# A change to a kernel

A Trainium2 kernel in raw Bass. Each change is traced through the code before it is run; then its result is given, and at the end why.

## The inputs

From the reference program:

~~~python
D_MODEL = 2048
BATCH = 1
SEQ = 256
DEPTH = 1
CHUNK = 64
EPS = 1e-6
S5_GROUPS = 32
S5_GROUP_DIM = 16
S5_WIDTH = S5_GROUPS * S5_GROUP_DIM
S5_STATE = 64
S5_DT_MIN = 1e-3
S5_DT_MAX = 1e-1
HG_HEADS = 6
HG_DK = 128
HG_DV = 128
HG_KEY_WIDTH = HG_HEADS * HG_DK
HG_WIDTH = HG_HEADS * HG_DV
ML_HEADS = 4
ML_DH = 192
ML_WIDTH = ML_HEADS * ML_DH
ML_CONV = 4
MIX_WIDTH = S5_WIDTH + HG_WIDTH + ML_WIDTH
N_BRANCH = 3
FFN_DIM = 5632
FFN_CONV = 3
IN_WIDTHS = (S5_WIDTH,
             HG_KEY_WIDTH, HG_KEY_WIDTH,
             HG_WIDTH, HG_WIDTH,
             ML_WIDTH, ML_WIDTH, ML_WIDTH,
             ML_HEADS, ML_HEADS,
             N_BRANCH * D_MODEL)
IN_TOTAL = 12040
_first_inputs = first_inputs
_narrow_inputs = first_inputs
MLA_HEADS = 8
Q_LORA = 512
KV_LORA = 512
QK_NOPE = 128
QK_ROPE = 64
V_DIM = 128
ROPE_THETA = 10000.0
Q_BLOCK = 128
DIL_HEADS = 8
DIL_DIM = 128
DIL_PATTERNS = ((128, 1), (512, 4), (2048, 16))
DIL_BLOCK = 64
N_BRANCH_2 = 2
def setup_inputs(seed=0):
    out = dict(first_inputs(seed))
    for name, value in second_inputs(seed + 1).items():
        if name != "x":
            out[name + "_2"] = value
    return out
def setup_inputs(seed=0):
    import zlib
    import numpy as np
    out = dict(_drawn_inputs(seed))
    spreads = {}
    factors = {'g_mix_2': 8.0,
     'b_gate_2': 8.0,
     'g_cq_2': 8.0,
     'w_uq_2': 8.0,
     'g_ckv_2': 8.0,
     'w_ukv_2': 6.286,
     'g_q_nope_2': 8.0,
     'g_q_rope_2': 8.0,
     'g_k_nope_2': 8.0,
     'g_k_rope_2': 8.0,
     'g_q_dil_2': 64.0,
     'g_k_dil_2': 64.0,
     'w_o_mla_2': 6.285,
     'g_ffn_2': 29.765}
    for name, (base, spread) in spreads.items():
        noise = np.random.default_rng([zlib.crc32(name.encode()), seed]).standard_normal(out[name].shape)
        drawn = base * np.exp(spread * noise) if base else spread * noise
        out[name] = __import__('jax').numpy.asarray(drawn.astype(out[name].dtype))
    for name, factor in factors.items():
        out[name] = (out[name] * factor).astype(out[name].dtype)
    return out
~~~

## The kernel

This version passes the check below. Parts that the changes do not touch are left out, as marked.

~~~python
from contextlib import ExitStack
import numpy as np
import concourse.bass as bass
from concourse import mybir
F32 = mybir.dt.float32
R32 = mybir.dt.float32r
I32 = mybir.dt.int32
ALU = mybir.AluOpType
ACT = mybir.ActivationFunctionType
AX = mybir.AxisListType
P = 128
T = 256
TB = T // P
D = 2048
KT = D // P
EPS = 1e-6
RING = 4
UNIT = KT * P
# ... lines 19 to 33 left out
SPLIT_UP = 34
# ... lines 35 to 41 left out
PI_IN = 3.1415925
VEC = [("mix_norm", 16), ("final_norm", 16), ("ffn_norm", 16), ("g_mix", 16), ("g_ffn", 16),
       ("b_gate", 32), ("ffn_conv", 4 * 88), ("ml_conv", 5 * 6), ("s5_d", 4), ("b_glu", 4), ("hg_lb", 6),
       ("hg_norm", 6), ("ml_norm", 6), ("g_cq", 4), ("g_ckv", 4), ("g_q_nope", 1), ("g_k_nope", 1),
       ("g_q_rope", 2), ("g_k_rope", 2), ("g_q_dil", 1), ("g_k_dil", 1), ("lam_re", 16), ("lam_im", 16),
       ("log_dt", 16), ("b_ig", 1), ("b_fg", 1)]
VAT, _n = {}, 0
for _name, _w in VEC:
    VAT[_name] = _n
    _n += _w
VCOLS = _n
U0, CX0, F0, O0, Q0, OG0 = 0, 4, 10, 16, 22, 28
M_TILES = 34
PIECES = []
for _h in range(ML):
    _j = 3 * (_h // 2)
    PIECES.append([(_j, 0, 128, 0), (_j + 1, 0, 64, 128)] if _h % 2 == 0
                  else [(_j + 1, 64, 128, 0), (_j + 2, 0, 128, 64)])
HEAD_ORDER = [8, 9, 10, 0, 11, 1, 12, 2, 13, 3, 14, 4, 15, 5, 6, 7]
# ... lines 61 to 66 stand in the diff
    return (2, c - 2 * KT) if c >= 2 * KT else ((1 if c < 20 else 0), c - KT)
def gate_tile(c):
    for first, last, at in ((0, 20, 62), (20, 38, 28), (38, 46, 82), (46, 48, 90)):
        if first <= c < last:
            return at + c - first
GATE_TILE = {gate_of(c): gate_tile(c) for c in range(GATES)}
WHOLE2 = 3
SPLIT2 = IN2 + GATES2 + TOKENS2
class Count:
    def __init__(self, sem):
        self.sem, self.base, self.i, self.per, self.k = sem, 0, None, 0, 0
    def add(self, n=1):
        self.k += n
    def value(self):
        if self.i is None or self.per == 0:
            return self.base + self.k
        return self.i * self.per + (self.base + self.k)
    def enter(self, i, per):
        self.base, self.k, self.i, self.per = self.base + self.k, 0, i, per
# ... lines 86 to 88 left out
class Units:
    def __init__(self, landed, rounded, lowered, consumed, drained):
        self.pos = 0
        self.landed, self.rounded, self.lowered, self.consumed, self.drained = (
            [Count(s) for s in sems] for sems in (landed, rounded, lowered, consumed, drained))
    def next(self, drained=True, split=False):
        s = self.pos % RING
        self.pos += 1
        self.landed[s].add(16)
        before, free = self.consumed[s].value(), self.drained[s].value()
        self.consumed[s].add()
        if split:
            self.rounded[s].add()
            self.lowered[s].add()
        if drained:
            self.drained[s].add()
        return s, self.landed[s].value(), before, self.consumed[s].value(), free
# ... lines 106 to 111 left out
    def leave(self, n):
        self.pos += (n - 1) * self.turns * RING
        for c in self.landed + self.rounded + self.lowered + self.consumed + self.drained:
            c.leave(n)
    def skip(self, n, drained=True, split=False):
        for _ in range(n):
            self.next(drained, split)
    def align(self, slot):
        while self.pos % RING != slot:
            self.pos += 1
    def token_flags(self, odd):
        return [(q < 2) == odd for q in range(RING)]
    def token_banks(self, odd):
        return [(self.pos + q) % RING for q, kept in enumerate(self.token_flags(odd)) if kept]
    def skip_tokens(self, groups, first=False):
        for g in range(groups):
            for kept in self.token_flags((g % 2 == 1) != first):
                self.next(kept, True)
    def all_drained(self):
        return [(c.sem, c.value()) for c in self.drained]
def build(nc, t, out):
    with ExitStack() as ctx:
        def sb(name, shape, dt=F32):
            return ctx.enter_context(nc.sbuf_tensor(name, shape, dt))
        def alias(name, base, shape, at=0, more=0):
# ... lines 137 to 142 stand in the diff
        vec = sb("vec", [P, VCOLS])
        cst = sb("cst", [P, 3, P])
        pick = sb("pick", [P, 3, 2 * HEADS - 1])
        w_if = sb("w_if", [P, KT, 32 + ML])
        ones = sb("ones", [P, P])
        acol = sb("acol", [P, TB, ML])
        lb = sb("lb", [P, 4, HG])
        s5c = sb("s5c", [P, 16, S5_STATES])
        s5p = sb("s5p", [P, S5_STEPS, 2, S5_STATES])
        small = sb("small", [P, 2, 8])
        xms = sb("xms", [P, T])
        xrs = sb("xrs", [P, T])
        xtmp = sb("xtmp", [P, T])
        sb("arena_pad", [P, -nc.sbuf_base % 128 // 4])
        ARENA = nc.sbuf_bytes_remaining // 4 // 16 * 16
        arena = sb("arena", [P, ARENA])
        arena_base = nc.sbuf_base - ARENA * 4
        def tiles(at, n):
            assert at + n * T <= ARENA, (at + n * T, ARENA)
            return arena[:, at:at + n * T].rearrange("p (k t) -> p k t", t=T)
        w_low = alias("w_low", ring_base, [P, RING, UNIT])
        w_high = alias("w_high", arena_base, [P, RING, UNIT], 94, W_SHIFT)
        mix_high, mix_low = (alias(f"mix_{n}", arena_base, [P, KT, T], a) for n, a in (("high", 46), ("low", 62)))
        in2_early = alias("in2_early", hT_base, [P, 8, 2, T])
        in2_mid = alias("in2_mid", arena_base, [P, 3, 2, T], 88)
        in2_next = alias("in2_next", arena_base, [P, 1, 2, T], 127)
        in2_late = alias("in2_late", arena_base, [P, KT - LATE, 2, T], 0)
        in2 = [part[:, k] for part, n in ((in2_early, 8), (in2_mid, 3), (in2_next, 1), (in2_late, KT - LATE))
               for k in range(n)]
        in2_high, in2_low = [x[:, 0] for x in in2], [x[:, 1] for x in in2]
        out_both = alias("out_both", arena_base, [P, 2, KT, T], 46)
        out_high, out_low = out_both[:, 0], out_both[:, 1]
# ... lines 175 to 183 stand in the diff
        ups = [part[:, k] for part in (up_early, up_late) for k in range(8)]
        acts_both = alias("acts_both", arena_base, [P, 2, FF_TILES, T], 0)
        acts_low, acts_high = acts_both[:, 0], acts_both[:, 1]
        MT = tiles(0, M_TILES)
        VN = arena[:, 34 * T:46 * T].rearrange("p (b h c) -> p b h c", b=TB, c=P)
        W = 94 * T
        CONV, CA, QH, KH = tiles(78 * T, 6), MT[:, CX0:CX0 + 6], tiles(W + 6 * T, 6), tiles(W + 12 * T, 6)
        rows = arena[0:ML, W + 18 * T:W + 24 * T].rearrange("p (k t) -> p k t", t=T)
        MB, TH = tiles(W + 24 * T, 4), tiles(W + 28 * T, 4)
        PM = arena[:, W:W + 6 * T].rearrange("p (h c) -> p h c", h=ML)
        HH, MSQ = CA, QH
        HK, HPR, HX1 = tiles(W, 6), tiles(W + 6 * T, 6), tiles(W + 12 * T, 6)
        HX0, HF, HQ = MT[:, CX0:CX0 + 6], MT[:, F0:F0 + 6], MT[:, Q0:Q0 + 6]
        PD = tiles(W + 18 * T, 6)
        PO = arena[:, W + 24 * T:W + 27 * T].rearrange("p (h c) -> p h c", h=HG)
        hmask = arena[:, W + 33 * T:W + 37 * T].bitcast(I32).rearrange("p (l c) -> p l c", l=8)
        HO, HSQ = HX1, HX0
        SR, SI = tiles(W, 4), tiles(W + 4 * T, 4)
# ... lines 202 to 204 left out
        s5_b, s5_c = arena[:, 12 * T:16 * T], arena[:, W + 12 * T:W + 16 * T]
        c_re, c_im, c_new, c_tmp = (arena[:, a * T:(a + 2) * T].rearrange("p (n c) -> p n c", c=S5_ROWS)
                                    for a in (106, 108, 102, 104))
        powers = arena[:, 90 * T:94 * T].rearrange("p (j n a) -> p j n a", j=4, a=S5_SIDE)
        ACTS = tiles(0, FF_TILES)
        cv = tiles(127 * T, 4)
        sum2, square2 = arena[:, 129 * T:130 * T], arena[:, 130 * T:131 * T]
        final_rs, mix2_rs = arena[:, 42 * T:43 * T], arena[:, 43 * T:44 * T]
        in2_rs = arena[:, 44 * T:45 * T]
        P2 = tiles(8 * T, 26)
        VD = arena[:, 34 * T:42 * T].rearrange("p (b h c) -> p b h c", b=TB, c=P)
# ... lines 216 to 218 left out
        VM = arena[:, 86 * T:94 * T].rearrange("p (b h c) -> p b h c", b=TB, c=P)
# ... lines 220 to 228 left out
        bank = [ctx.enter_context(nc.psum_tensor(f"bank{i}", [P, 2, T], F32)) for i in range(4)]
# ... lines 230 to 232 left out
        def sem(name):
            return ctx.enter_context(nc.semaphore(name))
# ... lines 235 to 238 left out
        drained = [sem(f"bank_drained{s}") for s in range(RING)]
# ... lines 240 to 248 left out
        norm_mean, norm_rooted, norm_done = sem("norm_mean"), sem("norm_rooted"), sem("norm_done")
        norm_rows, norm_spread = sem("norm_rows_ready"), sem("norm_rows_spread")
        conv_ready, conv_act, qk_ready = sem("ml_conv_ready"), sem("ml_conv_act"), sem("ml_qk_ready")
        if_summed, rows_abs, rows_log, rows_ready, rows_thr = (sem("ml_if_summed"), sem("ml_rows_abs"),
                                                               sem("ml_rows_log"), sem("ml_rows_ready"),
                                                               sem("ml_rows_threshold"))
        cast_done, cast_taken = sem("ml_broadcast_done"), sem("ml_broadcast_taken")
        ml_scored, ml_arg, ml_exp, ml_p = sem("ml_scored"), sem("ml_arg"), sem("ml_exp"), sem("ml_p")
        ml_den_taken = sem("ml_den_taken")
        ml_den, ml_rden, ml_num, ml_h = sem("ml_den"), sem("ml_rden"), sem("ml_num"), sem("ml_h")
        ml_done = sem("ml_done")
        hg_x, hg_scored, hg_taken, hg_out, hg_kept = (sem("hg_x"), sem("hg_scored"), sem("hg_taken"),
                                                      sem("hg_out"), sem("hg_kept"))
        hg_done = sem("hg_done")
        lb_arg, lb_exp = sem("hg_bound_arg"), sem("hg_bound_exp")
        s5_arg, s5_fn = sem("s5_arg"), sem("s5_function")
        s5_fed, s5_in, s5_states = sem("s5_fed"), sem("s5_input_turned"), sem("s5_states")
        s5_c_made = sem("s5_output_matrix_made")
        s5_pre, s5_gelu = sem("s5_pre"), sem("s5_gelu")
# ... lines 268 to 273 stand in the diff
        half_consumed = [sem(f"half_consumed{s}") for s in range(RING)]
        silu_pair, ff_done, conv_made = sem("silu_pair"), sem("ff_act_done"), sem("ff_conv_made")
        half_copied = sem("ff_low_half_copied")
        x_normed, gains_made = sem("x_normalised"), sem("mix2_gains_made")
        raw_squared2, raw_summed2 = sem("raw_squared_with_gain"), sem("raw_squares_with_gain_summed")
        merged_rounded, merged_lowered = sem("merged_rounded"), sem("merged_lowered")
        y_rounded, y_lowered = sem("y_rounded"), sem("y_lowered")
        y2_rounded, y2_lowered = sem("y2_rounded"), sem("y2_lowered")
        raw_rounded, raw_lowered = sem("raw_rounded"), sem("raw_lowered")
        raw_squared, raw_summed = sem("raw_squared"), sem("raw_squares_summed")
        acts_rounded, acts_lowered = sem("acts_rounded"), sem("acts_lowered")
        last_acts_lowered = sem("last_acts_lowered")
        down_drained = [sem(f"down_drained{b}") for b in range(2)]
        at_scored, at_max, at_exp, at_p = sem("at_scored"), sem("at_max"), sem("at_exp"), sem("at_p")
        at_turned, at_pt, at_out, at_kept = sem("at_turned"), sem("at_pt"), sem("at_out"), sem("at_kept")
        at_bias = sem("at_bias")
        in2_made, gate2_summed, gate2_done = sem("in2_made"), sem("gate2_summed"), sem("gate2_done")
        key_turned = sem("key_rope_turned")
        block = ctx.enter_context(nc.Block())
# ... lines 293 to 332 left out
        def _(sp):
# ... lines 334 to 365 left out
            halves = Units(half_landed, half_rounded, half_lowered, half_consumed, drained)
            def load_half(src, cols=HALF, after=None):
                s, _, before, _, _ = halves.next(False)
# ... lines 369 to 374 left out
            def load_gate(c):
                m, n = gate_of(c)
                for half in range(2):
                    load_half(t["w_gates"][KT * m + n][:, half * HALF:(half + 1) * HALF])
            for part in range(2):
                for half in range(2):
                    c = slice(half * 4 * ML_DH, (half + 1) * 4 * ML_DH)
# ... lines 382 to 390 left out
            for c in range(21, GATES - 1):
                load_gate(c)
            free = [c.value() for c in halves.consumed]
            load_gate(GATES - 1)
            free[2:] = [c.value() for c in halves.consumed[2:]]
            for half in range(2):
                load_half(t["w_glu"][0][:, half * HALF:(half + 1) * HALF])
            glu = [c.value() for c in halves.consumed[0:2]]
# ... lines 399 to 404 left out
            load_over(t["w_branch"][0], [(0, free[0]), (1, free[1])])
            load_over(t["w_branch"][1], [(2, free[2]), (3, free[3])])
            load_over(t["w_branch"][2], [(0, glu[0]), (1, glu[1])])
            load_over(t["w_branch"][3], [(2, free[2]), (3, free[3])])
# ... lines 409 to 436 left out
        def _(pe):
# ... lines 438 to 442 left out
            def mm(o, lhsT, rhs, first=True, last=True):
                return nc.tensor.matmul(o, lhsT, rhs, start=first, stop=last)
# ... lines 445 to 448 left out
            def unit(body):
                s, there, _, _, free = units.next()
                pe.wait_ge(landed[s], there)
                if not isinstance(free, int) or free > 0:
                    pe.wait_ge(drained[s], free)
                body(s).then_inc(consumed[s], 1)
            def unit_split(body, bank_used=True):
                s, _, _, _, free = units.next(split=True)
                pe.wait_ge(lowered[s], units.lowered[s].value())
                if bank_used and (not isinstance(free, int) or free > 0):
                    pe.wait_ge(drained[s], free)
# ... lines 460 to 580 left out
            def down(m):
                pe.wait_ge(acts_lowered, SPLIT_UP * (m + 1))
                with pe.Fori(0, 8) as i:
# ... lines 584 to 586 left out
                    for b in range(2):
                        pe.wait_ge(down_drained[b], down_free[b].value())
                        down_free[b].add()
# ... lines 590 to 610 left out
                    norm[0] += 1
                    pe.wait_ge(ones_set, 1)
                    pe.wait_ge(start_summed, 1)
                    for k in range(4):
                        last = mm(bank[RING][:, 1], ones[:], hT[:, k], k == 0, k == 3)
                    last.then_inc(norm_summed, 1)
            for j in range(RING):
                unit_split(project_split(mix_highs, mix_lows), bank_used=False)
            unit_split(project_split(mix_highs, mix_lows))
            pe.wait_ge(cst_landed, 48)
            pe.wait_ge(norm_done, 1)
            turn_factor(xrs)
            unit_split(project_split(mix_highs, mix_lows))
            for g in range(3):
                tokens(g % 2 == 1, mix_highs, mix_lows)
            rounds_split(6, project_split(mix_highs, mix_lows))
            pe.wait_ge(h_normed, KT)
            for k in range(KT):
# ... lines 629 to 655 stand in the diff
                if part:
                    pe.wait_ge(qk_ready, 1)
                for h in range(ML):
                    if h % 2 == 0:
                        s = take_half()
                    for o, q0, q1, e in PIECES[h]:
                        for n, (k, _, _, _) in enumerate(PIECES[h]):
                            c = (2 * (h % 2) + n) * ML_DH + e
                            last = mm(bank[4 + o // 2][q0:q1, o % 2], half_raw[:, s, c:c + q1 - q0], CA[:, k],
                                      n == 0, n == 1)
                    if h % 2:
                        last.then_inc(half_consumed[s], 1)
            pe.wait_ge(h_lowered, RING)
            gate()
            pe.wait_ge(rows_ready, 1)
            pe.wait_ge(qk_ready, 2)
            for b in range(TB):
                mm(bank[4][:, 0, b * ML:(b + 1) * ML], rows[:, 2, b * P:(b + 1) * P], ident[0:ML, 0:ML])
# ... lines 674 to 773 left out
            for c in range(GATES_FED, GATES):
# ... lines 775 to 779 left out
                for k in range(S5_TILES):
                    c = (f % 2 * S5_TILES + k) * P
                    last = mm(bank[4 + f // 2][:, f % 2], half_raw[:, s, c:c + P], GA[:, k], k == 0, k == 3)
                if f % 2:
                    last.then_inc(half_consumed[s], 1)
            y = [(u_high[:, k], y_low[:, U0 + k]) for k in range(4)]
            for m, at in enumerate((Q0, O0)):
                y += [(y_high[:, 6 * m + k], y_low[:, at + k]) for k in range(6)]
            def branch_parts(s, first):
                for o, lo, hi in ((bank[s][:, 1], 4, 10), (bank[RING + s][:, 0], 10, 16)):
                    if first and lo == 4:
                        pe.wait_ge(y_lowered, 2)
                    for k in range(lo, hi):
                        mm3(o, s, k, *y[k], k == lo, k == hi - 1)
            def branch_s5(s):
                for k in range(4):
                    last = mm3(bank[s][:, 0], s, k, *y[k], k == 0, k == 3)
                return last
            def branches(s):
# ... lines 799 to 804 stand in the diff
                if not isinstance(free, int) or free > 0:
                    pe.wait_ge(drained[s], free)
                branch_parts(s, j == 0)
                pair.append(s)
            pe.wait_ge(y_lowered, 3)
            for s in pair:
                branch_s5(s).then_inc(consumed[s], 1)
            for j in range(2):
                unit_split(branches)
            rounds_split(3, branches)
            merged_out(out_both)
            raw_unit(lambda waits: project_pairs(ups, waits))
            for j in range(3):
                unit_split(project_pairs(ups))
            rounds_split(21, project_pairs(ups))
            down(0)
            raw_unit(lambda waits: project_pairs(in2, waits), second=True)
            unit_split(project_pairs(in2))
            rounds_split(2, project_pairs(in2))
# ... lines 824 to 959 left out
        def _(act):
# ... lines 961 to 964 left out
            def link(ins):
                ins.then_inc(act_chain, 1)
                chain.add()
# ... lines 968 to 985 left out
            def round_weights(cols):
                s, there, _, _, _ = ahead.next(False, split=True)
                act.wait_ge(landed[s], there)
                A(w_high[:, s, 0:cols], ring[:, s, 0:cols], ACT.Copy).then_inc(rounded[s], 1)
# ... lines 990 to 995 left out
            def tokens(dst, g, split, factor=None, first=False):
# ... lines 997 to 1003 left out
                for b in range(TB):
                    A(dst[:, b, 4 * g:4 * g + 4].rearrange("p h c -> p (h c)"), bank_row[banks[b]],
                      ACT.Copy, scale=1.0 if factor is None else factor[:, b, 0:1]).then_inc(drained[banks[b]], 1)
            def round_merged(n, high, whole):
                s, _, _, _, free = units.next()
                act.wait_ge(drained[s], free + 1)
                A(high[:, n], whole[:, n], ACT.Copy).then_inc(merged_rounded, 1)
            def merge(high, whole, split):
                if not split:
                    ahead.skip(units.pos + KT - ahead.pos, False)
# ... lines 1014 to 1024 left out
            def round_raw(gain):
                norm[0] += 1
                def high(n):
                    s, _, _, _, free = units.next()
                    act.wait_ge(drained[s], free + 1)
                    A(ups[n][:, 0], xT[:, n], ACT.Copy, scale=v(gain, n)).then_inc(raw_rounded, 1)
# ... lines 1031 to 1038 left out
            def round_down_raw():
                def high(n):
                    A(in2_high[n], xT[:, n], ACT.Copy, scale=s5c[:, 0, n:n + 1]).then_inc(raw_rounded, 1)
# ... lines 1042 to 1078 left out
            for g in range(4):
                act.wait_ge(x_landed[g], 16)
                for k in range(4 * g, 4 * g + 4):
                    A(mix_high[:, k], xT[:, k], ACT.Copy, scale=v("mix_norm", k)).then_inc(start_rounded, 1)
# ... lines 1083 to 1092 left out
            for j in range(10):
                while ahead.pos <= j + AHEAD:
# ... lines 1095 to 1109 left out
            link(A(acol[:], bank[RING + 1][:, 1, 0:TB * ML].rearrange("p (b h) -> p b h", h=ML), ACT.Copy))
            for g in range(3):
                tokens(VN, g, True, acol)
            def apply(n, function):
                s, _, _, _, free = units.next()
                act.wait_ge(drained[s], free + 1)
                A(MT[:, n], MT[:, n], function).then_inc(mix_done, 1)
            def applied(at, n, function):
                with act.Fori(0, n) as i:
                    units.enter(i)
                    ahead.enter(i, drained=0, split=1)
                    for j in range(RING):
                        round_weights(UNIT)
                        apply(bass.ds(i * RING + (at + j), 1), function)
                units.leave(n)
                ahead.leave(n)
            applied(F0, 3, ACT.Sigmoid)
            applied(Q0, 2, ACT.Silu)
            for j in range(RING):
                if j < AHEAD:
# ... lines 1130 to 1144 stand in the diff
                    act.wait_ge(half_landed[s], there)
                    A(half_high[:, s], half_raw[:, s], ACT.Copy).then_inc(half_rounded[s], 1)
            act.wait_ge(conv_ready, 1)
            A(CA, CONV, ACT.Silu).then_inc(conv_act, 1)
            act.wait_ge(h_normed, KT)
            for q in range(RING):
                A(h_high[:, 4 * q:4 * q + 4], hT[:, 4 * q:4 * q + 4], ACT.Copy).then_inc(h_rounded, 1)
            act.wait_ge(rows_abs, 1)
            link(A(rows[:, 0], rows[:, 0], ACT.Exp, scale=-1.0))
            A(rows[:, 0], rows[:, 0], ACT.Ln, bias=1.0).then_inc(rows_log, 1)
            for n, (dst, scale) in enumerate(((QH, 1.0), (KH, ML_DH ** -0.5))):
                halves.next(False)
                s, _, _, there, _ = halves.next(False)
                act.wait_ge(half_consumed[s], there)
                for j in range(3):
                    last = A(dst[:, 2 * j:2 * j + 2], bank[4 + j][:], ACT.Copy, scale=scale)
                last.then_inc(qk_ready, 1)
                if n:
# ... lines 1163 to 1167 left out
            A(acol[:], bank[4][:, 0, 0:TB * ML].rearrange("p (b h) -> p b h", h=ML), ACT.Copy)
            for j in range(2):
                last = A(MB[:, 2 * j:2 * j + 2], bank[5 + j][:], ACT.Copy)
# ... lines 1171 to 1174 left out
            for j in range(2):
                last = A(TH[:, 2 * j:2 * j + 2], bank[5 + j][:], ACT.Copy)
# ... lines 1177 to 1195 left out
            for j in range(3):
                last = A(HO[:, 2 * j:2 * j + 2], bank[4 + j][:], ACT.Copy)
# ... lines 1198 to 1210 left out
            for m, at in enumerate((Q0, O0)):
                A(y_high[:, 6 * m:6 * m + 6], MT[:, at:at + 6], ACT.Copy).then_inc(y_rounded, 1)
# ... lines 1213 to 1216 left out
            for c in range(GATES_FED + 1, GATES - 1):
# ... lines 1218 to 1220 left out
            gate(GATES - 1)
            halves.next(False)
            s, _, _, there, _ = halves.next(False)
            act.wait_ge(half_consumed[s], there)
            for f in range(S5_TILES):
                last = A(MT[:, U0 + f], bank[4 + f // 2][:, f % 2], ACT.Sigmoid, bias=v("b_glu", f))
# ... lines 1227 to 1229 left out
            A(u_high[:], MT[:, U0:U0 + S5_TILES], ACT.Copy).then_inc(y_rounded, 1)
# ... lines 1231 to 1233 left out
            def round_act(n):
                A(acts_high[:, bass.ds(n, 1)], ACTS[:, bass.ds(n, 1)], ACT.Copy).then_inc(acts_rounded, 1)
            def copy_half():
                p = (units.pos - 1) % RING
# ... lines 1238 to 1240 left out
                A(xms[:], bank[s][:, 1], ACT.Copy).then_inc(half_copied, 1)
            def pair_round(i, cols, late, first=False):
                for j in range(2):
# ... lines 1244 to 1252 left out
                    convs.add()
# ... lines 1254 to 1256 left out
                    acts.add()
# ... lines 1258 to 1268 left out
            def feed_forward():
                half = SPLIT_UP // 2
                pair_round(0, [UNIT] * RING, (False, True), first=True)
                pair_rounds(1, half - 1, (True, True))
                pair_round(half, [UNIT] * RING, (True, False))
                pair_rounds(half + 1, 20 - half, (False, False))
                last = FF_TILES - 2
                pair_round(21, [UNIT] * 2 + [DOWN * P] * 2, (False, False))
                act.wait_ge(consumed[(units.pos - 1) % RING], units.consumed[(units.pos - 1) % RING].value())
                A(acts_high[:, SPLIT_UP:last], ACTS[:, SPLIT_UP:last], ACT.Copy).then_inc(acts_rounded, 1)
                act.wait_ge(ff_done, acts.value())
                A(acts_high[:, last:], ACTS[:, last:], ACT.Copy).then_inc(acts_rounded, 1)
# ... lines 1281 to 1291 left out
            for u in range(IN2 + GATES2):
# ... lines 1293 to 1295 left out
                if u == 14:
                    act.wait_ge(factor_turned, 2)
                    link(A(acol[:], bank[RING + 1][:, 1, 0:TB * ML].rearrange("p (b h) -> p b h", h=ML), ACT.Copy))
# ... lines 1299 to 1306 left out
                A(G2[:, g], G2[:, g], ACT.Sigmoid, bias=v("b_gate", g)).then_inc(gate2_done, 1)
# ... lines 1308 to 1322 left out
            def latent_drain(j, dst):
                s, _, _, there, _ = units.next()
                act.wait_ge(consumed[s], there)
                for half in range(2):
                    last = A(dst[half], bank[latent_banks(j) + half][:], ACT.Copy)
                last.then_inc(drained[s], 1)
            def four(x, j):
                return [x[:, 4 * j + 2 * half:4 * j + 2 * half + 2] for half in range(2)]
# ... lines 1331 to 1333 left out
            act.wait_ge(drained[(units.pos - 1) % RING], units.drained[(units.pos - 1) % RING].value())
# ... lines 1335 to 1338 left out
            act.wait_ge(drained[(units.pos - 1) % RING], units.drained[(units.pos - 1) % RING].value())
            act.wait_ge(drained[(units.pos - 2) % RING], units.drained[(units.pos - 2) % RING].value())
# ... lines 1341 to 1344 left out
            act.wait_ge(drained[(units.pos - 1) % RING], units.drained[(units.pos - 1) % RING].value())
            act.wait_ge(drained[(units.pos - 2) % RING], units.drained[(units.pos - 2) % RING].value())
# ... lines 1347 to 1352 left out
            def slope(d):
                A(BS[d % 2], band[:, 0:2], ACT.Copy, scale=SLOPES[d]).then_inc(at_bias, 1)
# ... lines 1355 to 1368 left out
            def keep(i):
# ... lines 1370 to 1372 left out
                A(high[:, h % HEADS], bank[OUTPUT][:, 0], ACT.Copy).then_inc(y2_rounded, 1)
                A(whole[:, h % HEADS], bank[OUTPUT][:, 0], ACT.Copy).then_inc(at_kept, 1)
# ... lines 1375 to 1378 left out
            ahead.skip(units.pos - ahead.pos, False)
            units.align(1)
            ahead.align(1)
            for i in range(2 * HEADS):
# ... lines 1383 to 1389 left out
                A(PS[i % 2], bank[TURNED][:], ACT.Copy).then_inc(at_pt, 1)
# ... lines 1391 to 1400 left out
        def _(dve):
# ... lines 1402 to 1405 left out
            M, ADD, SUB, MAX, MIN = ALU.mult, ALU.add, ALU.subtract, ALU.max, ALU.min
            def link(ins):
                ins.then_inc(dve_chain, 1)
                chain.add()
# ... lines 1410 to 1412 left out
            def tt(o, a, b, op=M):
                return V.tensor_tensor(o, a, b, op)
# ... lines 1415 to 1581 left out
            for u in range(MIX):
                while ahead.pos < min(MIX, max(u + AHEAD + 1, u // 2 + 6)):
# ... lines 1584 to 1592 left out
                if u == 3:
                    s5_angles_shifted()
                if u == 10:
                    hg_bounds()
                if u == 11:
                    s5_first_power()
                if 12 <= u < 20:
                    s5_power(u - 11) if u - 11 < S5_STEPS else s5_input_factors()
                if 20 <= u < 20 + ML_TILES:
                    last = ml_conv(u - 20)
                    if u == 19 + ML_TILES:
                        last.then_inc(conv_ready, 1)
                if 20 + ML_TILES <= u < 28 + ML_TILES:
                    s5_table((u - 20 - ML_TILES) // 4, (u - 20 - ML_TILES) % 4)
                if u >= MIX - KT:
                    k = u - (MIX - KT)
                    stt(hT[:, k], xT[:, k], v("mix_norm", k), xrs[:]).then_inc(h_normed, 1)
            drained_all()
# ... lines 1611 to 1617 stand in the diff
                    tt(half_low[:, s], half_raw[:, s], half_high[:, s].bitcast(F32), SUB).then_inc(half_lowered[s], 1)
            dve.wait_ge(if_summed, 1)
            link(V.tensor_scalar(rows[:, 2], bank[7][0:ML, 0], v("b_ig", 0, ML), None, ADD))
            link(V.tensor_scalar(rows[:, 3], bank[7][32:32 + ML, 0], v("b_fg", 0, ML), None, ADD))
            stt(rows[:, 0], rows[:, 3], -1.0, rows[:, 3], M, MAX).then_inc(rows_abs, 1)
            link(V.tensor_scalar(rows[:, 3], rows[:, 3], 0.0, None, MIN))
            for q in range(RING):
                k = slice(4 * q, 4 * q + 4)
                dve.wait_ge(h_rounded, q + 1)
                tt(h_low[:, k], hT[:, k], h_high[:, k].bitcast(F32), SUB).then_inc(h_lowered, 1)
            dve.wait_ge(rows_log, 1)
            link(tt(rows[:, 3], rows[:, 3], rows[:, 0], SUB))
            link(V.memset(rows[:, 4], 1.0))
            link(V.tensor_tensor_scan(rows[:, 1], rows[:, 4], rows[:, 3], 0.0, M, ADD))
            link(tt(rows[:, 2], rows[:, 2], rows[:, 1], SUB))
            link(V.tensor_tensor_scan(rows[:, 3], rows[:, 2], rows[:, 2], 0.0, MAX, MAX))
            tt(rows[:, 4], rows[:, 1], rows[:, 3], ADD).then_inc(rows_ready, 1)
            lower_gate()
# ... lines 1636 to 1690 left out
            def halves(ap, B):
                return ap.rearrange("p k t -> p (k t)").rearrange("p (n two b) -> p n two b", two=2, b=B)
            def meet(lvl):
                B = 1 << (lvl - 1)
# ... lines 1695 to 1697 left out
                x, q, k, pf, pr = (halves(a, B) for a in (X, HQ, HK, HF, HPR))
# ... lines 1699 to 1789 left out
                    V.tensor_tensor_scan(tmp_r[:, n], m, SR[:, n], 0.0, M, ADD)
                    last = V.tensor_tensor_scan(tmp_i[:, n], m, SI[:, n], 0.0, M, ADD)
                    if n == 1:
                        lower_gate()
                link(last)
                lower_gate()
                link(tt(SR, turn_c, tmp_r))
                link(tt(SI, turn_s, tmp_r))
                link(tt(tmp_r, turn_s, tmp_i))
                tt(tmp_i, turn_c, tmp_i).then_inc(s5_states, 1)
                dve.wait_ge(s5_states, f + 1)
                if f == 0:
                    s5_output_matrix(1)
                lower_gate()
            for c in range(GATES_FED, GATES):
                lower_gate()
                if c == GATES_FED + 1:
                    s5_kept(S5_TILES - 1)
            for m, at in enumerate((Q0, O0)):
# ... lines 1809 to 1816 stand in the diff
            lower_weights(UNIT)
            dve.wait_ge(y_rounded, 3)
            tt(y_low[:, U0:U0 + S5_TILES], MT[:, U0:U0 + S5_TILES], u_high[:].bitcast(F32), SUB).then_inc(y_lowered, 1)
            merges = [0]
            def merge(pair, third, high, low, split):
                base = merges[0]
                merges[0] += 1
                if not split:
                    ahead.skip(units.pos + KT - ahead.pos, False)
                def lower_merged(n):
                    dve.wait_ge(merged_rounded, KT * base + n + 1)
                    tt(low[:, n], out_sum[:, n], high[:, n].bitcast(F32), SUB).then_inc(merged_lowered, 1)
                for n in range(KT):
                    s, _, _, there, free = units.next()
                    if split or n >= KT - AHEAD:
                        lower_weights(UNIT)
                    if n > 1:
                        lower_merged(n - 2)
                    if n == KT - 1:
                        lower_merged(n - 1)
                    dve.wait_ge(consumed[s], there)
                    two = pair(n)
                    gated = tt(two, two, bank[s][:])
                    if third:
                        gated.then_inc(dve_chain, 1)
                        chain.add()
                        gated = tt(third(n), third(n), bank[RING + s][:, 0])
                    link(gated)
# ... lines 1845 to 1849 left out
                    if n == KT - 1:
                        dve.wait_ge(drained[s], free + 1)
# ... lines 1852 to 1863 left out
            def residual_raw(gain):
                def low(n):
                    lower_raw(n, ups[n][:, 0], ups[n][:, 1], v(gain, n))
                for n in range(KT):
                    s, _, _, there, free = units.next()
# ... lines 1869 to 1878 left out
                    if n == KT - 1:
                        dve.wait_ge(drained[s], free + 1)
# ... lines 1881 to 1918 left out
                                lower_weights(cols[4 * b + q])
                        dve.wait_ge(consumed[s], there)
                        n = i * 2 + b
                        x = xT[:, bass.ds(n, 1)]
                        link(tt(x, x, bank[4 + b][:, 0:1], ADD))
                        tt(x, x, bank[4 + b][:, 1:2], ADD).then_inc(down_drained[b], 1)
                with dve.Fori(0, 7) as i:
                    units.enter(i, turns=2, drained=0)
                    ahead.enter(i, turns=2, drained=0, split=1)
                    chain.enter(i, 2)
                    turn(i, [DOWN * P] * 8)
                units.leave(7)
                ahead.leave(7)
                chain.leave(7)
                turn(7, [DOWN * P] * 6 + [after] * AHEAD)
            def gate_pair(n):
                a, b = GATE_TILE[0, n], GATE_TILE[1, n]
                return tiles(a * T, b - a + 1)[:, ::b - a]
# ... lines 1937 to 1942 stand in the diff
            residual_raw("ffn_norm")
            pairs, convs, acts = Count(silu_pair), Count(conv_made), Count(acts_rounded)
            halves = Count(half_copied)
            def convolved(n, half, o, s):
                def w(c):
                    return vec[:, bass.ds(n * 4 + (VAT["ffn_conv"] + c), 1)]
                x = xtmp[:]
                halves.add()
                dve.wait_ge(half_copied, halves.value())
                tt(x, bank[s][:, 0], xms[:], ADD).then_inc(drained[s], 1)
                dve.wait_ge(drained[s], units.drained[s].value())
                link(tt(x, x, xrs[:]))
                link(V.tensor_scalar(o, x, w(2), w(3), M, ADD))
                link(stt(o[:, 1:], x[:, 0:T - 1], w(1), o[:, 1:], M, ADD))
                last = stt(o[:, 2:], x[:, 0:T - 2], w(0), o[:, 2:], M, ADD)
                made_half(last, half)
            def made_half(last, half):
                if half == 0:
                    last.then_inc(conv_made, 1)
                    convs.add()
# ... lines 1963 to 1965 left out
            def scaled(n, half, o, s):
                halves.add()
                dve.wait_ge(half_copied, halves.value())
                tt(o, bank[s][:, 0], xms[:], ADD).then_inc(drained[s], 1)
                dve.wait_ge(drained[s], units.drained[s].value())
                made_half(tt(o, o, xrs[:]), half)
            def pair_round(i, cols, made, first=False):
                for j in range(2):
                    for half in range(2):
                        s, _, _, there, _ = units.next()
                        lower_weights(cols[2 * j + half])
                        if first and 2 * j + half == 0:
                            raw_root()
                        dve.wait_ge(consumed[s], there)
                        made(i * RING + (2 * j + half), half, cv[:, 2 * j + half], s)
                    pairs.add()
# ... lines 1982 to 1984 left out
            def feed_forward(made, links):
                acts.add(SPLIT_UP)
                pair_round(0, [UNIT] * RING, made, first=True)
                with dve.Fori(0, 20) as i:
# ... lines 1989 to 1992 left out
                    halves.enter(i, RING)
# ... lines 1994 to 1999 left out
                halves.leave(20)
                convs.leave(20)
                pair_round(21, [UNIT] * 2 + [DOWN * P] * 2, made)
                for part in (slice(SPLIT_UP, FF_TILES - 2), slice(FF_TILES - 2, FF_TILES)):
                    acts.add()
# ... lines 2005 to 2010 left out
            base = units.pos
# ... lines 2012 to 2037 left out
            dve.wait_ge(drained[(units.pos - 1) % RING], units.drained[(units.pos - 1) % RING].value())
# ... lines 2039 to 2079 left out
            def key_step():
                root = root_step()
                for half in range(2):
                    last = stt(KR[:, half], KR[:, half], v("g_k_rope", half), root[:, 0])
# ... lines 2084 to 2090 left out
            def lower_ahead(u):
                while ahead.pos - base < min(SPLIT2, u + AHEAD + 1):
# ... lines 2093 to 2140 left out
            for half in range(2):
                for g in range(2):
                    k = 2 * half + g
                    last = stt(QR[:, k], QR[:, k], v("g_q_rope", half), root[:, g])
# ... lines 2145 to 2185 left out
            ahead.skip(units.pos - ahead.pos, False)
# ... lines 2187 to 2206 left out
        def _(pool):
# ... lines 2208 to 2210 left out
            def lower_acts():
                with pool.Fori(0, SPLIT_UP) as i:
                    acts.enter(i, 1)
                    acts.add()
# ... lines 2215 to 2218 left out
                acts.add(2)
# ... lines 2220 to 2246 left out
def host_layout(g):
    a = {}
    w = g["w_in"][0]
    at = np.cumsum([0, 512, 768, 768, 768, 768, 768, 768, 768, 4, 4])
# ... lines 2251 to 2258 left out
        for n, (_, lo, hi, e) in enumerate(PIECES[h]):
# ... lines 2260 to 2338 left out
    for lvl in range(1, 8):
        B = 1 << (lvl - 1)
# ... lines 2341 to 2356 left out
~~~

## The check

Each version is built for the chip and then run in the instruction-level simulator with its race detector on. The run must end, and the outputs must be finite and agree with the reference within bounds. A version can fail by a data race, a semaphore race, a deadlock, NaN or inf, wrong values, a read of memory that it has not written, or a refusal by the build. The simulator fills memory that was never written with NaN and refuses most reads of bytes that still belong to an earlier tile.

## Change 1, to the kernel above

~~~diff
--- before.py
+++ after.py
@@ -61,6 +61,7 @@
 IN2, GATES2, TOKENS2 = 26, 32, 8
 GATES, HALF = 48, UNIT // 2
 GATES_FED = 46
+GATE_BANKS = [1, 3, 2]
 def gate_of(c):
     if c < KT:
         return (0 if c < 4 else 1), c
@@ -137,6 +138,7 @@
             return nc.alloc_sbuf_tensor_at(name, shape, R32, offset=base + at * T * 4 + more)
         ring = sb("ring", [P, RING, UNIT])
         ring_base = nc.sbuf_base - RING * UNIT * 4
+        sb("ring_pad", [P, 32])
         xT = sb("xT", [P, KT, T])
         hT = sb("hT", [P, KT, T])
         hT_base = nc.sbuf_base - KT * T * 4
@@ -175,9 +177,10 @@
         y_high, y_low = alias("y_high", arena_base, [P, 12, T], 4), alias("y_low", arena_base, [P, M_TILES, T], 0)
         u_high = alias("u_high", arena_base, [P, S5_TILES, T], 127)
         h_high, h_low = alias("h_high", arena_base, [P, KT, T], 46), alias("h_low", hT_base, [P, KT, T])
+        h_both = alias("h_both", hT_base, [P, 2, (arena_base - hT_base) // (4 * T) + 46, T])
         half_raw = ring[:, 0:2].rearrange("p s (q c) -> p (s q) c", c=HALF)
         half_low = alias("half_low", ring_base, [P, RING, HALF])
-        half_high = alias("half_high", ring_base, [P, RING, HALF], 2 * UNIT // T)
+        half_high = alias("half_high", ring_base, [P, RING, HALF], 2 * UNIT // T, 64)
         y2_all, y2_band = alias("y2_all", arena_base, [P, HEADS, T], 0), alias("y2_band", arena_base, [P, HEADS, T], 26)
         y2_low = alias("y2_low", arena_base, [P, 26, T], 0)
         up_early, up_late = alias("up_early", hT_base, [P, 8, 2, T]), alias("up_late", arena_base, [P, 8, 2, T], 78)
@@ -268,6 +271,7 @@
         s5_gate, s5_done = sem("s5_gate"), sem("s5_done")
         s5_b_landed, s5_c_landed, s5_out = sem("s5_b_landed"), sem("s5_c_landed"), sem("s5_out")
         h_rounded, h_lowered = sem("h_rounded"), sem("h_lowered")
+        gate_copied, gate_added, gate_done = sem("gate_half_copied"), sem("gate_halves_added"), sem("gate_done")
         half_landed = [sem(f"half_landed{s}") for s in range(RING)]
         half_rounded = [sem(f"half_rounded{s}") for s in range(RING)]
         half_lowered = [sem(f"half_lowered{s}") for s in range(RING)]
@@ -629,27 +633,29 @@
                 last = mm(bank[7][0:32 + ML, 0], w_if[:, k], hT[:, k], k == 0, k == KT - 1)
             last.then_inc(if_summed, 1)
             halves = Units(half_landed, half_rounded, half_lowered, half_consumed, drained)
-            halves.drained = units.drained
+            gated = [0]
             def take_half():
                 s, there, _, _, _ = halves.next(False)
                 pe.wait_ge(half_landed[s], there)
                 return s
             def gate():
-                at = (halves.pos + 1) % RING
-                free = halves.drained[at].value()
-                if free > 0:
-                    pe.wait_ge(drained[at], free)
+                n = gated[0]
+                gated[0] += 1
+                at = GATE_BANKS[n % 3]
+                if n < 3:
+                    pe.wait_ge(drained[at], units.drained[at].value())
+                else:
+                    pe.wait_ge(gate_added, n - 2)
                 for half in range(2):
-                    s, _, _, _, _ = halves.next(half == 1, True)
+                    s, _, _, _, _ = halves.next(False, True)
                     pe.wait_ge(half_rounded[s], halves.rounded[s].value())
                     for j in range(KT // 2):
                         k, c = KT // 2 * half + j, slice(j * P, (j + 1) * P)
-                        mm(bank[at][:, 0], half_high[:, s, c], h_high[:, k], k == 0, False)
-                        mm(bank[at][:, 0], half_high[:, s, c], h_low[:, k], False, False)
+                        mm(bank[at][:], half_high[:, s, c], h_both[:, :, k], k == 0, False)
                     pe.wait_ge(half_lowered[s], halves.lowered[s].value())
                     for j in range(KT // 2):
                         k, c = KT // 2 * half + j, slice(j * P, (j + 1) * P)
-                        last = mm(bank[at][:, 0], half_low[:, s, c], h_high[:, k], False, k == KT - 1)
+                        last = mm(bank[at][:, 1], half_low[:, s, c], h_high[:, k], False, k == KT - 1)
                     last.then_inc(half_consumed[s], 1)
             pe.wait_ge(conv_act, 1)
             for part in range(2):
@@ -799,6 +805,7 @@
                 branch_parts(s, False)
                 return branch_s5(s)
             pair = []
+            pe.wait_ge(gate_added, GATES)
             for j in range(2):
                 s, _, _, _, free = units.next(split=True)
                 pe.wait_ge(lowered[s], units.lowered[s].value())
@@ -1130,15 +1137,22 @@
                     round_weights(UNIT)
                 apply(Q0 + 2 * RING + j, ACT.Silu)
             halves = Units(half_landed, half_rounded, half_lowered, half_consumed, drained)
-            halves.drained = units.drained
             halves_ahead = Units(half_landed, half_rounded, half_lowered, half_consumed, drained)
             halves_ahead.skip(4, False)
             def gate(c):
                 halves.next(False, True)
-                s, _, _, there, _ = halves.next(True, True)
+                s, _, _, there, _ = halves.next(False, True)
                 act.wait_ge(half_consumed[s], there)
                 at = gate_tile(c)
-                A(arena[:, at * T:(at + 1) * T], bank[s][:, 0], ACT.Sigmoid).then_inc(drained[s], 1)
+                A(arena[:, at * T:(at + 1) * T], bank[GATE_BANKS[c % 3]][:, 0], ACT.Copy).then_inc(gate_copied, 1)
+                if c:
+                    gate_function(c - 1)
+                if c == GATES - 1:
+                    gate_function(c)
+            def gate_function(c):
+                act.wait_ge(gate_added, c + 1)
+                at = gate_tile(c)
+                A(arena[:, at * T:(at + 1) * T], arena[:, at * T:(at + 1) * T], ACT.Sigmoid).then_inc(gate_done, 1)
             def round_gate():
                 for half in range(2):
                     s, there, _, _, _ = halves_ahead.next(False, split=True)
@@ -1611,7 +1625,16 @@
             dve.wait_ge(mix_done, 24)
             half_units = Units(half_landed, half_rounded, half_lowered, half_consumed, drained)
             half_units.skip(4, False)
+            gates = [0]
+            def add_gate(c):
+                dve.wait_ge(gate_copied, c + 1)
+                at = gate_tile(c)
+                x = arena[:, at * T:(at + 1) * T]
+                tt(x, x, bank[GATE_BANKS[c % 3]][:, 1], ADD).then_inc(gate_added, 1)
             def lower_gate():
+                if gates[0] >= 3:
+                    add_gate(gates[0] - 3)
+                gates[0] += 1
                 for half in range(2):
                     s, _, _, _, _ = half_units.next(False, split=True)
                     dve.wait_ge(half_rounded[s], half_units.rounded[s].value())
@@ -1809,8 +1832,8 @@
                 dve.wait_ge(y_rounded, m + 1)
                 tt(y_low[:, at:at + 6], MT[:, at:at + 6], y_high[:, 6 * m:6 * m + 6].bitcast(F32), SUB)\
                     .then_inc(y_lowered, 1)
-            for c in range(GATES):
-                units.drained[2 * c % RING + 1].add()
+            for c in range(GATES - 3, GATES):
+                add_gate(c)
             lower_weights(UNIT)
             dve.wait_ge(s5_gate, 1)
             tt(MT[:, U0:U0 + 4], MT[:, U0:U0 + 4], GA).then_inc(s5_done, 1)
@@ -1937,6 +1960,7 @@
             def gate_third(n):
                 at = GATE_TILE[2, n]
                 return arena[:, at * T:(at + 1) * T]
+            dve.wait_ge(gate_done, GATES)
             merge(gate_pair, gate_third, out_high, out_low, True)
             c2, c3 = VAT["final_norm"], VAT["g_mix"]
             tt(s5c[:, 0], vec[:, c2:c2 + KT], vec[:, c3:c3 + KT]).then_inc(gains_made, 1)
~~~

### Trace

1. Hunks in order.
- `GATE_BANKS = [1, 3, 2]`: gate c uses bank `GATE_BANKS[c % 3]`.
- `ring_pad` adds 128 bytes after `ring`, which moves xT, hT and the arena.
- `h_both` is a view over hT and the arena, and `half_high` moves 64 bytes up.
- New semaphores are `gate_copied`, `gate_added` and `gate_done`.
- PE `gate()` writes both halves of a bank with a 512-column moving operand, waits differently, and stops counting `drained`.
- PE waits `gate_added >= 48` before the branch units.
- ACT `gate(c)` copies column half 0 and applies Sigmoid one gate later.
- DVE gains `add_gate`, called three gates behind in `lower_gate`, with three more calls at the end. Its manual `drained` counts go.
- DVE waits `gate_done >= 48` before the merge.

2. Does `h_both` meet h_low and h_high exactly? The floor division needs `arena_base - hT_base` to be a multiple of 1024. VEC widths sum to 586 floats. The tensors after hT are then 586 + 384 + 45 + 576 + 128 + 8 + 24 + 256 + 256 + 16 + 768 = 3047 floats, or 12188 bytes, taking HEADS 8, S5_STATES 16 and S5_STEPS 8. With hT's 16384 this is 28572 bytes. A 128-aligned hT base gives a pad of 100 and a distance of 28672 = 28 * 1024. Rounding each tensor to 32 bytes gives 28608, padded again to 28672. The view has 28 + 46 = 74 rows per part: part 0, row k is h_low[k], and part 1, row k is arena tile 46 + k, which is h_high[k]. The step of 74 * 256 = 18944 elements fits 16 bits. The addresses agree.

3. Space. From base 0, arena_base is 32768 + 128 + 16384 + 28672 = 77952. Of about 212,800 bytes, about 134,850 remain. The highest printed use ends at tile 131, at 134144 bytes, leaving about 700. `h_both` ends at 49280 + 148 * 1024 = 200832. Both fit under that base.

4. Does the shifted `half_high` hit anything? Slots begin at ring bytes 16448, 20544, 24640 and 28736, and the last ends at 32832, 64 bytes into the 128-byte pad. Slot 1 now reaches 64 bytes into ring slot 3. MIX is 34 tiles + 12 token units = 46, so the next unit falls in ring slot 2. `w_branch[0]` thus lands in ring slot 2 after `free[0]` and `free[1]`, and `w_branch[1]` lands in ring slot 3 after `free[2]` and `free[3]`. The last high half in slot 1 belongs to gate 46 and is covered by `free[1]`, already waited on the same queue. The trailing bytes are released. At the front, gate 0's halves follow the q/k halves, which themselves follow the mix units on PE, and the Trainium skill gives matmuls program-order completion.

5. Arithmetic of a gate. `mm(bank[at][:], half_high, h_both[:, :, k], k == 0, False)` writes 512 fp32, one bank: half 0 gets high*low and half 1 gets high*high. The start flag is set only for k = 0 of the first half, clearing the whole bank once, as the PSUM page of the Trainium skill describes. `half_low * h_high` then adds into half 1. The sum of halves is the old three-term value. The missing stop on half 0 has no effect on accumulation, because the skill says `last_mm` behaves as 0.

6. Bank reuse. Gates 0, 1 and 2 take banks 1, 3 and 2 after `drained` at its full count. Gate 3 takes bank 1 after `gate_added >= 1`; gate 24, bank 1, after 22, so gate 21 is added; gate 47, bank 2, after 45, so gate 44 is added. ACT reads half 0, then DVE waits `gate_copied, c + 1` and reads half 1, so the two never meet in the bank. Whether hidden PE code between lines 674 and 773 uses bank 2 cannot be seen; printed users in this phase are banks 4 to 7.

7. `drained` bookkeeping. PE and ACT both drop `halves.drained = units.drained` and pass False. DVE drops its manual `add`. ACT no longer increments it. All three remain equal for later units. The lost guard before branches is replaced by `pe.wait_ge(gate_added, GATES)`, which also implies the copies, since each add follows its copy.

8. Data handoff of the arena tile: ACT Copy, DVE add after `gate_copied`, ACT Sigmoid after `gate_added`, DVE merge after `gate_done >= 48`. Gate 47 calls functions 46 and 47, making 48 increments. The add has one PSUM and one SBUF input, which is legal. No bias was used before, and none is used now.

9. Can the handshake cycle? DVE's lower call n adds gate n - 3, needing ACT's copy of gate n - 3. PE's gate n needs the same add, plus lowering n that follows it. ACT's gate c needs add c - 1, made at DVE call c + 2. So ACT at gate c requires DVE to have finished lowering c + 1, hence rounding c + 1 issued earlier on ACT, and all DVE work up to call c + 2. The four half slots allow rounding one gate ahead. First trips: gate 0 waits for no add, and gate 1 needs DVE call 3 to begin. A DVE wait between calls c + 1 and c + 2 on ACT work behind gate c would close a cycle. Those interleavings (ACT 1163 to 1220, DVE 1636 to 1789) are largely left out, so this stays open.

10. The printed tail of that question. DVE does calls 46 and 47, waits `y_rounded` 1 and 2, then adds 45, 46 and 47. ACT issues both `y_rounded` copies, then the loop over `range(47, 47)`, which is empty, then `gate(47)`. Its copy precedes function 46, and add 46 needs only the copy of gate 46. Add 47 needs the copy of gate 47, already issued, and function 47 follows. `gate(46)` needs add 45, which is after both `y_rounded`; its place is in hidden lines, plausibly 1213 to 1216. DVE's next wait, `s5_gate`, follows the adds, and ACT makes that after its gates. PE reaches `gate_added >= 48` after its GLU matmuls, so ACT's `half_consumed` wait is fed. No printed cycle exists.

11. Weighing. Layout, sums, bank reuse and counters close on printed lines. The riskiest new access is the combined `h_both` read, closed by the 28672-byte distance. The remaining danger is ACT's new wait on a later DVE call, a possible deadlock that no printed line establishes. The forecast is a pass, with deadlock the main alternative.

Verdict before the run: it passes the check (chance of passing: 70 in 100).

### Result

The version read memory that it had not written, or went out of bounds.

~~~text
RuntimeError: Attempt to read data for sbuf tensor h_both_63 (id: 39) accessed memory that's potentially conflicting with
  - h_high_61 (line 138, 
~~~

## Trying a fix

The message refuses a read through `h_both` of bytes that still belong to `h_high`; its next entries are cut. `line 138` belongs to `h_high`: it is the allocation in `alias`. ACT rounds with `A(h_high[:, 4 * q:4 * q + 4], ...)`, DVE writes `h_low`, and the changed `gate()` is the first code to read both through `h_both[:, :, k]`, a third tensor that nobody writes. The addresses agree (28 + 46 = 74 rows per part), but ownership does not follow addresses. The new alias and its matmul set this off. Both halves must be written through the tensor that reads them. Making `h_high` and `h_low` views of `h_both`, as `out_high` and `out_low` are of `out_both`, mends every writer at once. The other printed alias the change moves against its base, `half_high`, is written and read under its own name.

~~~diff
--- before.py
+++ after.py
@@ -177,6 +177,6 @@
         y_high, y_low = alias("y_high", arena_base, [P, 12, T], 4), alias("y_low", arena_base, [P, M_TILES, T], 0)
         u_high = alias("u_high", arena_base, [P, S5_TILES, T], 127)
-        h_high, h_low = alias("h_high", arena_base, [P, KT, T], 46), alias("h_low", hT_base, [P, KT, T])
         h_both = alias("h_both", hT_base, [P, 2, (arena_base - hT_base) // (4 * T) + 46, T])
+        h_low, h_high = h_both[:, 0, 0:KT], h_both[:, 1, 0:KT]
         half_raw = ring[:, 0:2].rearrange("p s (q c) -> p (s q) c", c=HALF)
         half_low = alias("half_low", ring_base, [P, RING, HALF])
~~~

The views keep the addresses and the type of the old aliases, so rounding, lowering and all three matmuls now use one tensor, and no space is added. The wide `h_both` also covers unrelated arena bytes; this is harmless if ownership goes by the bytes written, as the interleaved `y_high` and `y_low` suggest. The first run stopped at a gate read, so the `gate_added` handshake with its left-out lines remains untested, and a deadlock or bank race there is the main danger. Chance of passing: 77 in 100.

The patched version deadlocked.

~~~text
DeadlockException: Deadlock detected!
simulate(): machine quiescent with 45 timeline(s) still parked — deadlock:
  core 0 I-11658: parked on SemWait { wait: SyncWait { sync_type: semaphore, id: 143, ant_name: Some("norm_rooted"), wait_mode: sem_ge_imm, wait_value: Some(2), wait_reg: None }, receive_overhead_ns: 7 }
  core 0 I-11660: parked on DeviceAcquire { device: Engine { engine: DVE, component: WAIT_STAGE }, role: OTHER, parts: DeviceParts { mask: 65535, mode: 0 } }
  core 0 I-11662: parked on DeviceAcquire { device: Engine { engine: DVE, component: WAIT_STAGE }, role: OTHER, parts: DeviceParts { mask: 65535, mode: 0 } }
  core 0 I-11664: parked on DeviceAcquire { device: Engine { engine: DVE, component: WAIT_STAGE }, role: OTHER, parts: DeviceParts { mask: 65535, mode: 0 } }
[cut]
~~~

### A second try, on top of the first

The ownership fault is gone; a deadlock that it hid now shows. DVE is parked on `norm_rooted` at 2, a square root likely made by ACT; the cut list leaves ACT's own entry unseen. In the change, ACT's `gate(c)` runs `gate_function(c - 1)`, which waits `gate_added` at c. That add, number c - 1, is made only in DVE's `lower_gate` call c + 2, up to c = 45. The old `gate(c)` needed call c alone, through `half_consumed`. Where a norm falls between those calls, likely on left-out lines, DVE waits for ACT's root and ACT for DVE's later call. The repair must make ACT wait for nothing beyond call c: function c - 3, whose add opens call c before lowering c. The last three functions follow gate 47. Holding back only the Sigmoid keeps banks, copies and adds as they are.

~~~diff
--- before.py
+++ after.py
@@ -1146,8 +1146,9 @@
                 at = gate_tile(c)
                 A(arena[:, at * T:(at + 1) * T], bank[GATE_BANKS[c % 3]][:, 0], ACT.Copy).then_inc(gate_copied, 1)
-                if c:
-                    gate_function(c - 1)
+                if c > 2:
+                    gate_function(c - 3)
                 if c == GATES - 1:
-                    gate_function(c)
+                    for n in range(GATES - 3, GATES):
+                        gate_function(n)
             def gate_function(c):
                 act.wait_ge(gate_added, c + 1)
~~~

ACT's wait at gate c is already implied by `half_consumed`, since the add precedes lowering c on DVE. The count stays 45 + 3 = 48 for `gate_done`. Both `y_rounded` copies precede gate 47 on ACT, so DVE reaches adds 45 to 47. DVE's add n - 3 needs a copy that likely precedes rounding n. The remaining risk is hidden use of bank 2 or of a gate tile, and a race not reached yet; a pass is likelier. Chance of passing: 77 in 100.

The patched version passed the check.

The run confirms that the shared views and the later Sigmoid together pass; it was not run on a chip. The views name the same bytes at the same addresses, so for the refused read they only quiet the check; the deadlock goes with the one-gate lag. "all three matmuls" is wrong: the changed `gate()` has two `mm` calls. "nothing beyond call c" fails at gate 47, which waits for the final adds. Where the norm stands was guessed from left-out lines, and the cut message does not show ACT's wait, so the exact cycle is inferred.

## Why change 1 failed

The check's ban on reading bytes that still belong to an earlier tile decides the first fault: the writer's tensor counts, not the address. In the passing kernel the matmuls read `h_high` and `h_low` under the names that wrote them.

The second fault follows from the engines' in-order streams: an engine may wait only for work that the other engine can reach without anything that stands behind that wait. Before the change, ACT's `gate(c)` applied Sigmoid straight from the bank and waited for no DVE add.

On a chip. Only the checker objects to the refused read through `h_both`; by the code and the pages no harm to the result on a chip follows from that read (not run).

The trace in hindsight. Step 2 is true about the addresses but stopped short: it closed with "The addresses agree" and never asked under which tensor name the bytes were written. Step 11 went wrong when it called the read "closed by the 28672-byte distance". Equal addresses answer the chip's question, not the simulator's.

The printed code showed the pattern: combined reads elsewhere use one allocation with slices of it, as in `out_high, out_low = out_both[:, 0], out_both[:, 1]` and `acts_low, acts_high = acts_both[:, 0], acts_both[:, 1]`.

The sums recount correctly, with `HEADS`, `S5_STATES` and `S5_STEPS` taken as 8, 16 and 8 rather than printed as definitions. The slot walk in step 4 and the waits in step 6 also hold. Step 10 calls `s5_gate` DVE's next wait after the adds, but the printed `lower_weights(UNIT)` stands between them and its body is hidden, so that order was not checked.

Step 9 named the second danger rightly: gate c on ACT needs DVE's call c + 2. It left the question open, and step 11 still forecast a pass. The second run bore the danger out once the refused read was gone. A comparison with the old code was open on printed lines: the new wait reached two calls further than `half_consumed` had. The patched version removes that reach until gate 47.

To carry over. When a change adds a second alias over bytes in order to read two buffers in one operand, check that the writers use that same tensor or slices of it. Matching addresses alone do not satisfy this simulator. When a change adds a handshake between two engines, compare how far ahead each new wait reaches with what the old waits already required; a longer reach needs proof that no wait in between is for work that stands behind the new wait.
